# A change to a kernel

A Trainium2 kernel in raw Bass. Each change is traced through the code before it is run; then its result is given, and at the end why.

## The inputs

From the reference program:

~~~python
D_MODEL = 1024
BATCH = 1
SEQ = 512
DEPTH = 2
DEC_BATCH = 1
DEC_SEQ = 256
PAST_LEN = 128
N_MIXERS = 2
N_A = (DEPTH + 1) // 2
N_B = DEPTH // 2
CHUNK = 64
EPS = 1e-6
MLSTM_HEADS = 4
MLSTM_QK = D_MODEL // 2
MLSTM_V = D_MODEL
MLSTM_DK = MLSTM_QK // MLSTM_HEADS
MLSTM_DV = MLSTM_V // MLSTM_HEADS
MLSTM_IN = 2 * MLSTM_QK + 2 * MLSTM_V + 4 * MLSTM_HEADS
M_INIT = -1e30
GLA_HEADS = 4
GLA_K = D_MODEL // 2
GLA_V = D_MODEL
GLA_DK = GLA_K // GLA_HEADS
GLA_DV = GLA_V // GLA_HEADS
GLA_RANK = 16
GLA_TAU = 16.0
GLA_IN = 2 * GLA_K + 2 * GLA_V + 2 * GLA_RANK
D_FF = ((8 * D_MODEL // 3 + 255) // 256) * 256
kernel_name = "bidir_mlstm_gla_hybrid_encoder"
_drawn_inputs = setup_inputs
def setup_inputs(seed: int = 0) -> dict:
    key = jax.random.key(seed)
    ks = jax.random.split(key, 20)
    f32 = jnp.float32
    nrm = lambda k, s, sc: jax.random.normal(k, s, f32) * sc
    gate_offset = jnp.repeat(jnp.array([0.0, 3.0, 0.0, 3.0], f32), MLSTM_HEADS)
    return {
        "x_prompt": nrm(ks[0], (BATCH, SEQ, D_MODEL), 1.0),
        "x_sample": nrm(ks[1], (DEC_BATCH, DEC_SEQ, D_MODEL), 1.0),
        "norm_mix_g": 1.0 + nrm(ks[2], (DEPTH, D_MODEL), 0.02),
        "norm_ffn_g": 1.0 + nrm(ks[3], (DEPTH, D_MODEL), 0.02),
        "norm_final_g": 1.0 + nrm(ks[4], (D_MODEL,), 0.02),
        "mlstm_w_in": nrm(ks[5], (N_A, D_MODEL, MLSTM_IN), D_MODEL ** -0.5),
        "mlstm_b_gate": gate_offset + nrm(ks[6], (N_A, 4 * MLSTM_HEADS), 0.1),
        "mlstm_head_g": 1.0 + nrm(ks[7], (N_A, MLSTM_V), 0.02),
        "mlstm_w_out": nrm(ks[8], (N_A, MLSTM_V, D_MODEL), MLSTM_V ** -0.5),
        "gla_w_in": nrm(ks[9], (N_B, D_MODEL, GLA_IN), D_MODEL ** -0.5),
        "gla_w_a2": nrm(ks[10], (N_B, 2, GLA_RANK, GLA_K), GLA_RANK ** -0.5),
        "gla_b_a": nrm(ks[11], (N_B, 2, GLA_K), 0.1),
        "gla_head_g": 1.0 + nrm(ks[12], (N_B, GLA_V), 0.02),
        "gla_w_out": nrm(ks[13], (N_B, GLA_V, D_MODEL), GLA_V ** -0.5),
        "ffn_w_gu": nrm(ks[14], (DEPTH, D_MODEL, 2 * D_FF), D_MODEL ** -0.5),
        "ffn_w_down": nrm(ks[15], (DEPTH, D_FF, D_MODEL), D_FF ** -0.5),
    }
def setup_inputs(seed=0):
    import zlib
    import numpy as np
    out = dict(_drawn_inputs(seed))
    spreads = {}
    factors = {'norm_ffn_g': 2.774,
     'norm_final_g': 2.872,
     'mlstm_head_g': 3.997,
     'gla_b_a': 2.954,
     'gla_head_g': 6.312}
    for name, (base, spread) in spreads.items():
        noise = np.random.default_rng([zlib.crc32(name.encode()), seed]).standard_normal(out[name].shape)
        drawn = base * np.exp(spread * noise) if base else spread * noise
        out[name] = __import__('jax').numpy.asarray(drawn.astype(out[name].dtype))
    for name, factor in factors.items():
        out[name] = (out[name] * factor).astype(out[name].dtype)
    return out
~~~

## The kernel

This version passes the check below. Parts that the changes do not touch are left out, as marked.

~~~python
from contextlib import ExitStack
import concourse.bass as bass
from concourse import mybir
F32 = mybir.dt.float32
F32R = mybir.dt.float32r
ALU = mybir.AluOpType
ACT = mybir.ActivationFunctionType
P = 128
SEQS = (512, 256)
T = sum(SEQS)
HT = T // 2
TT = T // P
D = 1024
KC = D // P
NH = 4
DK = 128
DV = 256
QK = NH * DK
DFF = 2816
W = 256
EPS = 1e-6
M_INIT = -1e30
GLA_TAU = 16.0
RANK = 16
PIVOT = P // 2 - 1
BLOCKS = (8, 8, 6)
PAIRS = 25
PQ, PK, PV_, PO, POUT = 0, 1, 2, 4, 6
PGU, PDN = (8, 14, 20), (12, 18, 23)
FFP = sum(BLOCKS) // 2
NORM_S = (0, 32, 48, 80)
Y_S = (16, 64)
FIRST_T = (0, 0, 0, 0, 4, 4)
LAST_T = (3, 3, 3, 3, 5, 5)
OUTS = [(0, 0), (0, 1), (0, 2), (0, 3), (1, 3), (1, 2), (1, 1), (1, 0), (0, 4), (0, 5), (1, 5), (1, 4)]
PIECES = [[(0, j) for j in range(4)], [(1, j) for j in range(4)], [(0, 4), (0, 5), (1, 4), (1, 5)]]
UPD = ((0, 1, 2, 4), (3, 2, 1, 5))
TURN = (3, 2, 4, 7)
def span(d, j):
    if d == 0:
        return j * P, (LAST_T[j] + 1 - j) * P
    return FIRST_T[j] * P, (j + 1 - FIRST_T[j]) * P
def offsets():
    out, at = {}, [0, 0]
    for d in range(2):
        for j in range(TT):
            out[d, j] = at[d]
            at[d] += span(d, j)[1]
    assert at[0] == at[1]
    return out, at[0]
OFF, PW = offsets()
def build(nc, x_prompt, x_sample, norm_mix_g, norm_ffn_g, norm_final_g,
# ... lines 53 to 59 left out
    with ExitStack() as ctx:
        def sb(name, shape, dt=F32, to=ctx):
            return to.enter_context(nc.sbuf_tensor(name, shape, dt))
        def sem(name):
            return ctx.enter_context(nc.semaphore(name))
# ... lines 65 to 70 left out
            hs_g1 = sb("hs_g1", [P, TT, DV], F32, r)
            junk = sb("junk", [P, DV], F32, r)
        with ExitStack() as r:
            b0_sum = sb("b0_sum", [P, 2, T], F32, r)
        rstd = sb("rstd", [P, 2, HT])
        sq_sum = sb("sq_sum", [P, 2, HT])
        sq_new = sb("sq_new", [P, HT])
        with ExitStack() as r:
            rows_g = sb("rows_g", [96, T], F32R, r)
        rows = sb("rows", [64, T])
        ones = sb("ones", [P, P])
        ident = sb("ident", [P, P])
        with ExitStack() as r:
            vec_rows = sb("vec_rows", [64, P], F32, r)
            cols = sb("cols", [P, TT, 100], F32, r)
            gate_raw = sb("gate_raw", [P, KC, 2 * RANK], F32, r)
        w_a2 = sb("w_a2", [96, 2, QK], F32R)
        vec = sb("vec", [P, 64])
        gate_bias = sb("gate_bias", [P, 1])
        head_sq = sb("head_sq", [P, 2, TT])
        head_rstd = sb("head_rstd", [P, 2, TT])
# ... lines 92 to 98 left out
            hs_m = sb("hs_m", [P, 2, TT, DV], F32, r)
# ... lines 100 to 111 left out
        HR = 2 * T + TT * (DV + 1)
# ... lines 113 to 128 left out
                g_soft = sb("g_soft", [100, T], F32, r2)
                g_log = sb("g_log", [64, T], F32, r2)
                g_cum = sb("g_cum", [64, T], F32, r2)
# ... lines 132 to 137 left out
        bank = [ctx.enter_context(nc.psum_tensor(f"bank{i}", [P, 512], F32)) for i in range(8)]
# ... lines 139 to 151 left out
        consts = sem("consts")
# ... lines 153 to 155 left out
        taken = [sem(f"taken{s}") for s in range(2)]
# ... lines 157 to 169 left out
        hsq_done, hln_done, hrstd_done, hsn_done, tr_ready = (
            sem("hsq_done"), sem("hln_done"), sem("hrstd_done"), sem("hsn_done"), sem("tr_ready"))
# ... lines 172 to 176 left out
        a2_zero, a2_split, rows_hi = sem("a2_zero"), sem("a2_split"), sem("rows_hi")
# ... lines 178 to 186 left out
            def load_x(t):
                src = x_prompt[0, t * P:(t + 1) * P, :] if t < 4 else x_sample[0, (t - 4) * P:(t - 3) * P, :]
                sp.dma_start(xs[:, t, :], src).then_inc(x_loaded[t], 16)
# ... lines 190 to 197 left out
            def load_w(q, s, src, wait=True):
                if wait:
                    sp.wait_ge(w_lo_ready, 2 * q + s - 1)
                sp.dma_start(raw[s][:, 0:src.shape[1], :], src).then_inc(raw_loaded[s], 16)
# ... lines 202 to 243 left out
        def _(pe):
            def mm(out, lhsT, rhs, start, stop):
                return nc.tensor.matmul(out, lhsT, rhs, start=start, stop=stop)
            def group(out, wh, wl, rh, rl, half, kdim, before=None, k_from=0, last_k=True):
                for k in range(k_from, kdim):
                    if before is not None:
                        before(k)
                    r0, r1 = rh(k)[:, halves[half]], rl(k)[:, halves[half]]
                    mm(out, wh(k), r0, k == 0, False)
                    mm(out, wh(k), r1, False, False)
                    last = mm(out, wl(k), r0, False, k == kdim - 1 and last_k)
                return last
# ... lines 256 to 258 left out
            def tile_begin(q, s):
                pe.wait_ge(w_lo_ready, 2 * q + s + 1)
                pe.wait_ge(taken[s], 4 * q)
            def tile_group(s, g, parts, kdim, before=None):
                half, m = g // 2, g % 2
                cs = slice(m * P, (m + 1) * P)
                last = group(bank[4 * s + g][:, 0:HT], lambda k: w_hi[s][:, k, cs], lambda k: w_lo[s][:, k, cs],
                             *parts, half, kdim, before)
                last.then_inc(mm_done, 1)
                return last
            def tile_seq(q, s, parts, kdim, before=(None,) * 4, hook=None):
                hook = hook or {}
                tile_begin(q, s)
                for g in range(4):
                    last = tile_group(s, g, parts, kdim, before[g])
                    if g in hook:
                        hook[g]()
            def sum_squares(e, half):
                if e == 0:
                    pe.wait_ge(sq_acc, 8 * (half + 1))
                else:
                    pe.wait_ge(sq_acc, 16 * e + 14 + 2 * half)
                mm(bank[3 * half][:, 0:HT], ones[:, :], sq_sum[:, half, :], True, True).then_inc(ss_done, 1)
            def parts_of(e, half):
                def before(k):
                    pe.wait_ge(lo_ready, NORM_S[e] + 8 * half + k + 1)
                return before
            pe.wait_ge(consts, 4)
            pe.wait_ge(vec_loaded, 16 * 8)
            nc.tensor.transpose(bank[7][:, 0:64], vec_rows[:, :], ident[0:64, 0:64]).then_inc(vec_t, 1)
            def x_chunks(half):
                for t in range(3):
# ... lines 291 to 305 left out
            def mlstm(q0):
                q1 = q0 + POUT
                pe.wait_ge(taken[0], 4 * q1)
                pe.wait_ge(taken[1], 4 * q1)
                def scores(h):
                    if h:
                        pe.wait_ge(p_ready, 12 * h)
                    if h >= 2:
                        pe.wait_ge(ht_ready, Y_S[0] + 4 * (h - 1))
                    for j in range(TT):
                        first, last_t = FIRST_T[j] * P, (LAST_T[j] + 1) * P
                        out = bank[j][:, :] if j < 4 else bank[4][:, (j - 4) * 256:(j - 3) * 256]
                        mm(out, k_of[h][:, j * P:(j + 1) * P], q_of[h][:, first:last_t], True, True
                           ).then_inc(st_ready, 1)
                def maxima(h, piece):
                    n = 3 * h + piece
                    if n:
                        pe.wait_ge(exp_done, 4 * n)
                    for d, cs, at_c in ([(0, slice(0, 512), 0)], [(1, slice(0, 512), 0)],
                                        [(0, slice(512, T), 0), (1, slice(512, T), 256)])[piece]:
                        r = 32 * d + h
                        last = mm(bank[5][:, at_c:at_c + cs.stop - cs.start],
                                  ident[0:36, r:r + 1].to_broadcast([36, P]), rows[0:36, cs], True, True)
                    last.then_inc(cm_ready, 1)
                def output(h, i):
                    d, t = OUTS[i]
                    n = 12 * h + i
                    if n >= 2:
                        pe.wait_ge(fin_done, n - 1)
                    pe.wait_ge(p_ready, 12 * h + (t + 1 if i < 4 else 8 if i < 8 else 12))
                    js = range(FIRST_T[t], t + 1) if d == 0 else range(t, LAST_T[t] + 1)
                    for j in js:
                        at_c = OFF[d, j] + t * P - span(d, j)[0]
                        last = mm(bank[6 + n % 2][:, 0:DV + 1], decay[:, h % 2, d, at_c:at_c + P],
                                  v_all[:, h, j, :], j == js[0], j == js[-1])
                    last.then_inc(pv_ready, 1)
                def turn(h, g, b):
                    half, cc = g // 2, g % 2
                    pe.wait_ge(hsn_done, TT * (h + 1))
                    for t in range(3):
                        last = nc.tensor.transpose(bank[b][:, t * P:(t + 1) * P],
                                                   hs_m[:, h % 2, 3 * half + t, cc * P:(cc + 1) * P], ident[:, :])
                    last.then_inc(tr_ready, 1)
                pe.wait_ge(v_ones, 1)
                scores(0)
                for piece in range(3):
                    maxima(0, piece)
                for h in range(NH):
                    for i in range(12):
                        output(h, i)
                        if h + 1 < NH and i % 4 == 0:
                            maxima(h + 1, i // 4)
                        if h and i in (5, 9):
                            pe.wait_ge(p_ready, 12 * (h + 1))
                            turn(h - 1, (i - 5) // 2, (i - 5) // 2)
                            turn(h - 1, (i - 5) // 2 + 1, (i - 5) // 2 + 1)
                    if h + 1 < NH:
                        scores(h + 1)
                pe.wait_ge(ht_ready, Y_S[0] + 4 * (NH - 1))
                return lambda g: turn(NH - 1, g, 4 + g)
            def logit(h, d, half, b):
                mm(bank[b][:, 0:HT], w_a2[:, d, h * DK:(h + 1) * DK], rows_g[:, halves[half]], True, True
                   ).then_inc(z_ready, 1)
            def gla(q0):
                q1 = q0 + POUT
                pe.wait_ge(taken[0], 4 * q1)
                pe.wait_ge(taken[1], 4 * q1)
                def gate_logits(h):
                    if h >= 2:
                        pe.wait_ge(state_step, 8 * (h - 1))
                        pe.wait_ge(a_taken, 3 * (h - 1))
                        pe.wait_ge(kt_taken, 2 * (h - 1))
                        if h >= 3:
                            pe.wait_ge(ht_ready, Y_S[1] + 4 * (h - 2))
                    for d in range(2):
                        for half in range(2):
                            logit(h, d, half, 3 * d + half)
# ... lines 383 to 397 left out
                def keys_by_token(h, d):
                    if d == 0:
                        pe.wait_ge(z_taken, 4 * min(h + 2, NH))
                        if h >= 2:
                            pe.wait_ge(ht_ready, Y_S[1] + 4 * (h - 2) + 3)
                    if d == 1 and h:
                        pe.wait_ge(hsn_done, TT * (NH + h))
                    for i, t in enumerate(UPD[d]):
                        last = nc.tensor.transpose(bank[4 + 3 * d][:, i * P:(i + 1) * P],
                                                   ke[:, h % 2, d, t * P:(t + 1) * P], ident[:, :])
                    last.then_inc(kt_ready, 1)
                def updates(h, d):
                    pe.wait_ge(kt_taken, 2 * h + d + 1)
                    if d == 0 and h:
                        pe.wait_ge(hsn_done, TT * (NH + h - 1) + 4)
                    if d == 1:
                        pe.wait_ge(z_taken, 4 * min(h + 2, NH))
                        pe.wait_ge(state_step, 8 * h)
                    for i, t in enumerate(UPD[d]):
                        last = mm(bank[5 - 5 * d + i // 2][:, (i % 2) * DV:(i % 2 + 1) * DV], k_tok[:, d, i, :],
                                  v_all[:, h, t, 0:DV], True, True)
                        if i % 2:
                            last.then_inc(u_ready, 1)
# ... lines 421 to 438 left out
                def turn(h, g, b):
                    half, cc = g // 2, g % 2
                    pe.wait_ge(hsn_done, TT * (NH + h) + 3 * (half + 1))
                    for t in range(3):
                        last = nc.tensor.transpose(bank[b][:, t * P:(t + 1) * P],
                                                   hs_g[h % 2][:, 3 * half + t, cc * P:(cc + 1) * P], ident[:, :])
                    last.then_inc(tr_ready, 1)
# ... lines 446 to 476 left out
                def gates(half):
                    group(bank[4 + half][:, 0:HT], lambda k: g_hi[:, k, :], lambda k: g_lo[:, k, :],
                          *h_parts, half, KC, parts_of(e, half)).then_inc(gate_mm, 1)
# ... lines 480 to 525 left out
                def y_before(half):
                    def before(k):
                        pe.wait_ge(lo_ready, Y_S[L] + 4 * (k // 2) + 2 * half + k % 2 + 1)
                    return before
# ... lines 530 to 543 left out
                def first_sum(q, e):
                    pe.wait_ge(taken[0], 4 * (q + 1))
                    sum_squares(e, 0)
# ... lines 547 to 560 left out
                    def a_before(half):
                        def before(k):
                            pe.wait_ge(a_ready, f0 + 4 * (k // 2) + 2 * half + k % 2 + 1)
                        return before
# ... lines 565 to 576 left out
            for t in range(TT):
                for hf in range(2):
                    n = 2 * t + hf
                    pe.wait_ge(ht_ready, 96 + 8 * (t // 3) + 4 * hf + 4)
                    if n == 0:
                        pe.wait_ge(taken[1], 8 * PAIRS)
                    if t:
                        pe.wait_ge(fin_copied[hf], t)
# ... lines 585 to 589 left out
        def _(act):
            def split(q, s, wait=True):
                act.wait_ge(raw_loaded[s], 16 * (q + 1))
                if wait:
                    act.wait_ge(mm_done, 8 * q + (4 * s - 4))
                nc.scalar.copy(w_hi[s][:, :, :], raw[s][:, :, :]).then_inc(w_hi_ready, 1)
            def high(s, out):
                act.wait_ge(ht_ready, s + 1)
                nc.scalar.copy(out, ht[:, s % 4, :]).then_inc(hi_ready, 1)
            def log_exp_table():
                nc.scalar.preload_act_table_set("natural_log_exp_and_others")
            def norm(e):
                for half in range(2):
                    act.wait_ge(ss_done, 2 * e + half + 1)
                    nc.scalar.activation(rstd[:, half, :], bank[3 * half][:, 0:HT], ACT.Ln,
                                         bias=eps_col[:, 0:1], scale=1.0 / D).then_inc(ln_done, 1)
                    act.wait_ge(ln_done, 2 * e + half + 1)
                    nc.scalar.activation(rstd[:, half, :], rstd[:, half, :], ACT.Exp, scale=-0.5).then_inc(rstd_done, 1)
                    for c in range(KC if e < 4 else 0):
                        high(NORM_S[e] + 8 * half + c, h_hi[:, c, halves[half]])
            def y_high(L, h, g):
                high(Y_S[L] + 4 * h + g, y_hi[2 * h + g % 2][:, halves[g // 2]])
            def take(q, s, g):
                act.wait_ge(mm_done, 8 * q + (4 * s + g + 1))
                return bank[4 * s + g][:, 0:HT]
            def head_norm(L, h, hs, order, taken):
                for n, t in enumerate(order):
                    taken(t)
                    nc.scalar.activation(junk[:, :], hs[:, t, :], ACT.Square,
                                         accum_out=head_sq[:, h % 2, t:t + 1]).then_inc(hsq_done, 1)
                    act.wait_ge(hsq_done, TT * (NH * L + h) + n + 1)
                act.wait_ge(hsq_done, TT * (NH * L + h + 1))
                nc.scalar.activation(head_rstd[:, h % 2, :], head_sq[:, h % 2, :], ACT.Ln,
                                     bias=eps_col[:, 0:1], scale=1.0 / DV).then_inc(hln_done, 1)
                act.wait_ge(hln_done, NH * L + h + 1)
                nc.scalar.activation(head_rstd[:, h % 2, :], head_rstd[:, h % 2, :], ACT.Exp,
                                     scale=-0.5).then_inc(hrstd_done, 1)
            def mlstm():
                log_exp_table()
                act.wait_ge(cols_ready, 2)
                def decays(h, piece):
                    n = 3 * h + piece
                    act.wait_ge(cm_ready, n + 1)
                    if h >= 2:
                        act.wait_ge(pv_ready, 12 * (h - 1))
                    for d, j in PIECES[piece]:
                        t0, w = span(d, j)
                        c0 = t0 if piece < 2 else t0 - 512 + 256 * d
                        nc.scalar.activation(decay[:, h % 2, d, OFF[d, j]:OFF[d, j] + w], bank[5][:, c0:c0 + w],
                                             ACT.Exp, bias=cols[:, j, 32 * d + h:32 * d + h + 1],
                                             scale=-1.0).then_inc(exp_done, 1)
                for piece in range(3):
                    decays(0, piece)
                for h in range(NH):
                    if h + 1 < NH:
                        decays(h + 1, 0)
                        decays(h + 1, 1)
                    if h:
                        y_high(0, h - 1, 0)
                        y_high(0, h - 1, 1)
                    if h + 1 < NH:
                        decays(h + 1, 2)
                    if h:
                        y_high(0, h - 1, 2)
                        y_high(0, h - 1, 3)
                    order = (3, 2, 1, 0, 5, 4)
                    if h >= 2:
                        act.wait_ge(hsn_done, TT * (h - 1))
                    head_norm(0, h, hs_m[:, h % 2], order,
                              lambda t: act.wait_ge(fin_done, 12 * h + OUTS.index((1, t)) + 1))
                for g in range(4):
                    y_high(0, NH - 1, g)
            def softplus(h, d, part, z, out):
                n = 2 * h + d
                if part == 0:
                    act.wait_ge(z_taken, 2 * n + 2)
                    nc.scalar.activation(out, z, ACT.Abs).then_inc(z_abs, 1)
                else:
                    act.wait_ge(z_abs, n + 1)
                    nc.scalar.activation(out, out, ACT.Exp, scale=-1.0).then_inc(z_exp, 1)
                    act.wait_ge(z_exp, n + 1)
                    nc.scalar.activation(out, out, ACT.Ln, bias=ones[:, 0:1]).then_inc(z_ln, 1)
            def gla():
                def take_scores(h, g):
                    n = 3 * h + g
                    act.wait_ge(a_mm, n + 1)
                    if h:
                        act.wait_ge(o_mm, n - 2)
                    nc.scalar.copy(a_sb[:, g], bank[2 + g % 2][:, :]).then_inc(a_taken, 1)
                def take_keys(h, d):
                    n = 2 * h + d
                    act.wait_ge(kt_ready, n + 1)
                    if h:
                        act.wait_ge(u_ready, 2 * n - 2)
                    nc.scalar.copy(k_tok[:, d], bank[4 + 3 * d][:, :]).then_inc(kt_taken, 1)
# ... lines 685 to 698 left out
                def first_states(h, d):
                    n = 2 * h + d
                    if h and d == 0:
                        act.wait_ge(o_mm, 3 * h)
                    act.wait_ge(e_ready, 6 * h + 3 * d + 1)
                    for i in (0, 3):
                        act.wait_ge(u_ready, 2 * n + 1 + i // 2)
                        t = UPD[d][i]
                        nc.scalar.mul(s_piv[:, d, i, :], bank[5 - 5 * d + i // 2][:, (i % 2) * DV:(i % 2 + 1) * DV],
                                      step_exp[:, d, t - d:t - d + 1]).then_inc(first_state, 1)
# ... lines 709 to 792 left out
                def first_softplus(d):
                    for part in range(2):
                        softplus(0, d, part, ht[:, 0:2, :], ht[:, 2:4, :])
# ... lines 796 to 864 left out
        def _(dve):
            V = nc.vector
            def split(q, s):
                dve.wait_ge(w_hi_ready, 2 * q + s + 1)
                V.tensor_tensor(w_lo[s][:, :, :], raw[s][:, :, :], w_hi[s][:, :, :].bitcast(F32),
                                ALU.subtract).then_inc(w_lo_ready, 1)
            def ring(s):
                if s >= 4:
                    dve.wait_ge(lo_ready, s - 3)
            def norm_half(e, half):
                dve.wait_ge(rstd_done, 2 * e + half + 1)
                for c in range(KC):
                    if e < 4:
                        s = NORM_S[e] + 8 * half + c
                        ring(s)
                        out = ht[:, s % 4, :]
                    else:
                        out = y_fin[:, c, halves[half]]
                    V.scalar_tensor_tensor(out=out, in0=xT[:, c, halves[half]], scalar=gain[e][:, c:c + 1],
                                           in1=rstd[:, half, :], op0=ALU.mult, op1=ALU.mult).then_inc(ht_ready, 1)
            def add_residual(q, s, g, c):
                dve.wait_ge(mm_done, 8 * q + (4 * s + g + 1))
                dve.wait_ge(taken[s], 4 * q + g)
                hs = halves[g // 2]
                if isinstance(c, int):
                    x, src = xT[:, c, hs], bank[4 * s + g][:, 0:HT]
                else:
                    x = xT[:, bass.ds(c, 1), hs]
                    src = bank[4 * s + g][:, 0:HT].rearrange("p (a n) -> p a n", a=1)
                V.tensor_tensor(x, x, src, ALU.add).then_inc(taken[s], 1)
            def y_take(L, h, g, b):
                s = Y_S[L] + 4 * h + g
                c = 2 * h + g % 2
                dve.wait_ge(tr_ready, 16 * L + 4 * h + g + 1)
                ring(s)
                V.scalar_tensor_tensor(out=ht[:, s % 4, :], in0=bank[b][:, 0:HT], scalar=head_g[L][:, c:c + 1],
                                       in1=o_gate[:, c, halves[g // 2]], op0=ALU.mult,
                                       op1=ALU.mult).then_inc(ht_ready, 1)
            def mlstm():
                row = (lambda d, h: 32 * d + h)
                def weights(h, k, piece):
                    n = 12 * h + 4 * piece + k
                    d, j = PIECES[piece][k]
                    t0, w = span(d, j)
                    dve.wait_ge(mask_done, n + 1)
                    dve.wait_ge(st_ready, TT * h + (4 if piece < 2 else 6))
                    first = FIRST_T[j] * P
                    src = bank[j][:, t0 - first:t0 - first + w] if j < 4 else \
                        bank[4][:, (j - 4) * 256 + t0 - first:(j - 4) * 256 + t0 - first + w]
                    at_d = decay[:, h % 2, d, OFF[d, j]:OFF[d, j] + w]
                    V.tensor_tensor(at_d, at_d, src, ALU.mult).then_inc(p_ready, 1)
                def finish(h, i):
                    d, t = OUTS[i]
                    n = 12 * h + i
                    b = bank[6 + n % 2]
                    dve.wait_ge(pv_ready, n + 1)
                    if n:
                        dve.wait_ge(fin_done, n)
                    r = 64 + row(d, h)
                    V.tensor_scalar(den[:, 0:1], b[:, DV:DV + 1], -1.0, cols[:, t, r:r + 1], ALU.mult, ALU.max
                                    ).then_inc(den_step, 1)
                    dve.wait_ge(den_step, 3 * n + 1)
                    V.tensor_scalar(den[:, 0:1], b[:, DV:DV + 1], den[:, 0:1], None, ALU.max).then_inc(den_step, 1)
                    dve.wait_ge(den_step, 3 * n + 2)
                    V.reciprocal(den[:, 1:2], den[:, 0:1]).then_inc(den_step, 1)
                    dve.wait_ge(den_step, 3 * n + 3)
                    out = hs_m[:, h % 2, t, :]
                    if d == 0:
                        V.tensor_scalar(out, b[:, 0:DV], den[:, 1:2], None, ALU.mult).then_inc(fin_done, 1)
                    else:
                        V.scalar_tensor_tensor(out=out, in0=b[:, 0:DV], scalar=den[:, 1:2], in1=out,
                                               op0=ALU.mult, op1=ALU.add).then_inc(fin_done, 1)
                for h in range(NH):
                    for piece in range(3):
                        for k in range(4):
                            weights(h, k, piece)
                    for i in range(12):
                        finish(h, i)
                        if h and i in (5, 9):
                            for g in range((i - 5) // 2, (i - 5) // 2 + 2):
                                y_take(0, h - 1, g, g)
                for g in range(4):
                    y_take(0, NH - 1, g, 4 + g)
            def logits(h, d, banks, out):
                for half in range(2):
                    dve.wait_ge(z_ready, 4 * h + 2 * d + half + 1)
                    V.tensor_scalar(out[half], bank[banks[half]][:, 0:HT],
                                    b_a[:, 4 * d + h:4 * d + h + 1], None, ALU.add).then_inc(z_taken, 1)
            def log_gates(h, d, z, soft, sums):
                dve.wait_ge(z_ln, 2 * h + d + 1)
                V.scalar_tensor_tensor(out=soft, in0=z, scalar=0.0, in1=soft, op0=ALU.min, op1=ALU.subtract
                                       ).then_inc(lg_ready, 1)
                dve.wait_ge(lg_ready, 2 * h + d + 1)
                if h:
                    dve.wait_ge(e_ready, 6 * h)
                for t in range(TT):
                    lo = t * P
                    ts = slice(lo, lo + P) if d == 0 else slice(lo + P - 1, lo - 1 if t else None, -1)
                    V.tensor_tensor_scan(sums[:, ts], ones[:, :], soft[:, ts], 0.0,
                                         ALU.mult, ALU.add).then_inc(scanned, 1)
            def pivots(h, d, sums):
                dve.wait_ge(scanned, TT * (2 * h + d + 1))
# ... lines 967 to 982 left out
            def gla():
# ... lines 984 to 996 left out
                def sum_directions(h, g):
                    n = 3 * h + g
                    dve.wait_ge(a_masked, 2 * n + 2)
                    a = a_sb[:, g]
                    V.tensor_tensor(a[:, :, 0, :], a[:, :, 0, :], a[:, :, 1, :], ALU.add).then_inc(a_summed, 1)
                def take_outputs(h, g):
                    dve.wait_ge(hrstd_done, NH + 3 * h + g + 1)
                    if h >= 2:
                        dve.wait_ge(tr_ready, 16 + 4 * (h - 1))
                    for i in range(2):
                        t = 2 * g + i
                        V.tensor_scalar(hs_g[h % 2][:, t, :], bank[5 + g][:, i * DV:(i + 1) * DV],
                                        head_rstd[:, h % 2, t:t + 1], None, ALU.mult).then_inc(hsn_done, 1)
                def head_logits(h):
                    if h >= 2:
                        dve.wait_ge(kt_ready, 2 * (h - 1))
                    for d in range(2):
                        logits(h, d, (3 * d, 3 * d + 1), [ke[:, h % 2, d, hs] for hs in halves])
                head_logits(1)
                for d in range(2):
                    dve.wait_ge(e_ready, 3 * d + 3)
                    k_of_0 = ke[:, 0, d, :]
                    V.tensor_tensor(k_of_0, k_of_0, k_of[0], ALU.mult).then_inc(qk_ready, 1)
                for h in range(NH):
                    sl = (h + 1) % 2
# ... lines 1022 to 1040 left out
                    if h + 2 < NH:
                        head_logits(h + 2)
                    take_outputs(h, 0)
                    take_outputs(h, 1)
                take_outputs(NH - 1, 2)
                for g in range(4):
                    y_take(1, NH - 1, g, 4 + g)
            V.memset(ones[:, :], 1.0).then_inc(consts, 1)
            V.memset(eps_col[:, :], EPS).then_inc(consts, 1)
            dve.wait_ge(vec_t, 1)
            V.tensor_copy(vec[:, :], bank[7][:, 0:64]).then_inc(vec_ready, 1)
            dve.wait_ge(vec_ready, 1)
            for half in range(2):
                for c in range(KC):
                    j = 8 * half + c
                    dve.wait_ge(x_t, j + 1)
                    V.tensor_copy(xT[:, c, halves[half]], bank[j % 8][:, 0:HT]).then_inc(x_taken, 1)
                if half == 0:
                    split(0, 0)
                    for a in range(2):
# ... lines 1061 to 1063 left out
                        lo = g_lo[:, :, :].rearrange("p k (b a r) -> p k b a r", b=2, a=2)[:, :, :, a, 0:4]
                        V.tensor_tensor(lo, src, hi.bitcast(F32), ALU.subtract).then_inc(gw_lo, 1)
                    norm_half(0, 0)
            norm_half(0, 1)
            for L in range(2):
                q0 = PAIRS * L
                split(q0, 1)
                for half in range(2):
                    dve.wait_ge(gate_mm, 2 * L + half + 1)
                    if L == 0:
                        dve.wait_ge(bias_loaded, 64)
                        V.tensor_scalar(g_pre[0:100, halves[half]], bank[4 + half][0:100, 0:HT],
                                        gate_bias[0:100, 0:1], None, ALU.add).then_inc(gate_rows, 1)
                    else:
                        src, dst = bank[4 + half][:, 0:HT], rows_g[:, halves[half]]
                        V.tensor_copy(dst, src[0:96, :]).then_inc(rows_hi, 1)
                        dve.wait_ge(rows_hi, half + 1)
                        V.tensor_tensor(dst[64:96, :], src[64:96, :], dst[64:96, :].bitcast(F32), ALU.subtract
                                        ).then_inc(gate_rows, 1)
                split(q0 + 1, 0)
                split(q0 + 1, 1)
                split(q0 + 2, 0)
                if L == 0:
                    n = 0
                    def step(ins):
                        ins.then_inc(gate_dve, 1)
                    one = ones[0:36, 0:1]
# ... lines 1091 to 1097 left out
                            step(V.tensor_tensor_scan(g_cum[p, ts], ones[p, 0:1].to_broadcast([p.stop - p.start, b - a]),
                                                      g_log[p, ts], 0.0, ALU.mult, ALU.add))
                        dve.wait_ge(gate_dve, 3 if p.start == 0 else 5)
                    dve.wait_ge(gw_zero, 1)
                    step(V.tensor_tensor(g_cols[0:36, :], g_pre[0:36, :], g_cum[0:36, :], ALU.subtract))
                    dve.wait_ge(gate_dve, 6)
                    for p in (slice(0, 36), slice(32, 36)):
                        for a, b in ((0, SEQS[0]), (SEQS[0], T)):
                            ts = slice(a, b) if p.start == 0 else slice(b - 1, a - 1 if a else None, -1)
                            step(V.tensor_tensor_scan(rows[p, ts], ones[p, 0:1].to_broadcast([p.stop - p.start, b - a]),
                                                      g_cols[p, ts], M_INIT, ALU.mult, ALU.max))
                        dve.wait_ge(gate_dve, 8 if p.start == 0 else 10)
                    step(V.tensor_tensor(g_log[0:36, :], g_cum[0:36, :], rows[0:36, :], ALU.add))
                    V.memset(v_all[:, :, :, DV:DV + 1], 1.0).then_inc(v_ones, 1)
                def first_gates(d):
                    flat = ht[:, :, :].rearrange("p a n -> p (a n)")
                    log_gates(0, d, flat[:, 0:T], flat[:, T:2 * T], b0_sum[:, d, :])
                    pivots(0, d, b0_sum[:, d, :])
                if L == 1:
                    logits(0, 0, (3, 7), [ht[:, 0, :], ht[:, 1, :]])
                    first_gates(0)
                with dve.Fori(0, 2) as i:
# ... lines 1120 to 1134 left out
                def last_pair(q, c, e, more):
                    split(q, 1)
                    for g in range(4):
                        add_residual(q, 0, g, c + g % 2)
                    if more:
                        split(q + 1, 0)
                    for g in range(3):
                        add_residual(q, 1, g, c + 2 + g % 2)
                    norm_half(e, 0)
                    add_residual(q, 1, 3, c + 3)
                    norm_half(e, 1)
                def pair(q, c):
                    split(q, 1)
                    for g in range(4):
                        add_residual(q, 0, g, c + g % 2)
                    split(q + 1, 0)
                    for g in range(4):
                        add_residual(q, 1, g, c + (2 + g % 2))
                pair(q0 + POUT, 0)
                last_pair(q0 + POUT + 1, 4, 2 * L + 1, True)
                for b, nb in enumerate(BLOCKS):
# ... lines 1156 to 1173 left out
                    if L == 0 and b == 1:
                        dve.wait_ge(a2_split, 1)
                        w = w_a2[32:64, :, :]
                        V.tensor_tensor(w, w_a2_raw[32:64, :, :], w.bitcast(F32), ALU.subtract).then_inc(a2_split, 1)
                    if b < 2:
                        with dve.Fori(0, 2) as i:
# ... lines 1180 to 1187 left out
        def _(pool):
            G = nc.gpsimd
            sq_steps = [1]
            def square(src, first, half, n):
                if first:
                    G.tensor_tensor(sq_sum[:, half, :], src, src, ALU.mult).then_inc(sq_acc, 1)
                    return
                pool.wait_ge(sq_acc, n)
                G.tensor_tensor(sq_new[:, :], src, src, ALU.mult).then_inc(sq_mul, 1)
                sq_steps[0] += 1
                pool.wait_ge(sq_mul, sq_steps[0])
                G.tensor_tensor(sq_sum[:, half, :], sq_sum[:, half, :], sq_new[:, :], ALU.add).then_inc(sq_acc, 1)
            def low(s, out, hi):
                pool.wait_ge(hi_ready, s + 1)
                G.tensor_tensor(out, ht[:, s % 4, :], hi.bitcast(F32), ALU.subtract).then_inc(lo_ready, 1)
            def norm_low(e, half):
                for c in range(KC if e < 4 else 0):
                    low(NORM_S[e] + 8 * half + c, h_lo[:, c, halves[half]], h_hi[:, c, halves[half]])
            def y_low(L, h, g):
                c, hs = 2 * h + g % 2, halves[g // 2]
                low(Y_S[L] + 4 * h + g, y_lo[c][:, hs], y_hi[c][:, hs])
            def squares(q, e):
                for n in range(16):
                    i, s, g = n // 8, n // 4 % 2, n % 4
                    c = 4 * i + 2 * s + g % 2
                    if n == 15:
                        norm_low(e, 0)
                    if c == 0:
                        pool.wait_ge(ss_done, 2 * (e - 1) + g // 2 + 1)
                    pool.wait_ge(taken[s], 4 * (q + i) + g + 1)
                    square(xT[:, c, halves[g // 2]], c == 0, g // 2, 16 * e + n)
                norm_low(e, 1)
            def head_scale(L, h, hs, order):
                pool.wait_ge(hrstd_done, NH * L + h + 1)
                for t in order:
                    G.tensor_scalar(hs[:, t, :], hs[:, t, :], head_rstd[:, h % 2, t:t + 1], None, ALU.mult
                                    ).then_inc(hsn_done, 1)
            def causal(ap, d, tiles, done):
                sign = 1 if d == 0 else -1
                pat = [[sign, P]] if tiles == 1 else [[0, tiles], [sign, P]]
                G.affine_select(out=ap, in_=ap, pattern=pat, compare_op=ALU.is_ge, fill=0.0, base=0,
                                channel_multiplier=-sign).then_inc(done, 1)
            def mlstm():
                def masks(h, piece):
                    for k, (d, j) in enumerate(PIECES[piece]):
                        pool.wait_ge(exp_done, 12 * h + 4 * piece + k + 1)
                        c = OFF[d, j] + (0 if d == 0 else span(d, j)[1] - P)
                        causal(decay[:, h % 2, d, c:c + P], d, 1, mask_done)
                for piece in range(3):
                    masks(0, piece)
                for h in range(NH):
                    if h + 1 < NH:
                        masks(h + 1, 0)
                        masks(h + 1, 1)
                    if h:
                        y_low(0, h - 1, 0)
                        y_low(0, h - 1, 1)
                    if h + 1 < NH:
                        masks(h + 1, 2)
                    if h:
                        y_low(0, h - 1, 2)
                        y_low(0, h - 1, 3)
                    head_scale(0, h, hs_m[:, h % 2], range(TT))
                for g in range(4):
                    y_low(0, NH - 1, g)
            def gla():
                def scale_qk(h, d):
                    for i, (part, of) in enumerate(((qe, q_of), (ke, k_of))[:2 if h else 1]):
                        pool.wait_ge(e_ready, 6 * h + 3 * d + i + 2)
                        p = part[:, h % 2, d, :]
                        G.tensor_tensor(p, p, of[h], ALU.mult).then_inc(qk_ready, 1)
                def masks(h, g):
                    n = 3 * h + g
                    pool.wait_ge(a_taken, n + 1)
                    for d in range(2):
                        causal(a_sb[:, g, :, d, :], d, 2, a_masked)
                for d in range(2):
                    scale_qk(0, d)
                for h in range(NH):
                    for g in range(3):
                        masks(h, g)
                    if h + 1 < NH:
                        scale_qk(h + 1, 0)
                        scale_qk(h + 1, 1)
                    if h:
                        for g in range(4):
                            y_low(1, h - 1, g)
                for g in range(4):
                    y_low(1, NH - 1, g)
            G.memset(ident[:, :], 0.0).then_inc(sq_mul, 1)
            pool.wait_ge(sq_mul, 1)
            G.affine_select(out=ident[:, :], in_=ident[:, :], compare_op=ALU.not_equal, fill=1.0, base=0,
                            pattern=[[-1, P]], channel_multiplier=1).then_inc(consts, 1)
            G.memset(gate_bias[:, :], 0.0).then_inc(consts, 1)
            G.memset(den[:, :], 0.0).then_inc(a_ready, 4)
            G.memset(g_cols[:, :], 0.0)
            G.memset(g_hi[:, :, :].bitcast(mybir.dt.uint32), 0)
            G.memset(g_lo[:, :, :].bitcast(mybir.dt.uint32), 0).then_inc(gw_zero, 1)
            for half in range(2):
                for c in range(KC):
                    n = 8 * half + c
                    pool.wait_ge(x_taken, n + 1)
                    square(xT[:, c, halves[half]], c == 0, half, n)
                norm_low(0, half)
# ... lines 1292 to 1313 left out
_INS = ["x_prompt", "x_sample", "norm_mix_g", "norm_ffn_g", "norm_final_g", "mlstm_w_in", "mlstm_b_gate",
        "mlstm_head_g", "mlstm_w_out", "gla_w_in", "gla_w_a2", "gla_b_a", "gla_head_g", "gla_w_out",
        "ffn_w_gu", "ffn_w_down"]
_OUTS = [(1, SEQS[0], D), (1, SEQS[1], D)]
def kernel(**inputs):
# ... lines 1319 to 1323 left out
    for name in _INS:
        a = _np.ascontiguousarray(inputs[name])
        arrays[f"in_{name}_dram"] = a
        args.append(nc.dram_tensor(f"in_{name}_dram", a.shape, mybir.dt.from_np(a.dtype), kind="ExternalInput").ap())
    for i, shape in enumerate(_OUTS):
        args.append(nc.dram_tensor(f"out_{i}_dram", shape, F32, kind="ExternalOutput").ap())
# ... lines 1330 to 1333 left out
~~~

## The check

Each version is built for the chip and then run in the instruction-level simulator with its race detector on. The run must end, and the outputs must be finite and agree with the reference within bounds. A version can fail by a data race, a semaphore race, a deadlock, NaN or inf, wrong values, a read of memory that it has not written, or a refusal by the build. The simulator fills memory that was never written with NaN and refuses most reads of bytes that still belong to an earlier tile.

## Change 1, to the kernel above

~~~diff
--- before.py
+++ after.py
@@ -33,6 +33,7 @@
 FIRST_T = (0, 0, 0, 0, 4, 4)
 LAST_T = (3, 3, 3, 3, 5, 5)
 OUTS = [(0, 0), (0, 1), (0, 2), (0, 3), (1, 3), (1, 2), (1, 1), (1, 0), (0, 4), (0, 5), (1, 5), (1, 4)]
+TURN_AT, SCORES_AT = (4, 6), 8
 PIECES = [[(0, j) for j in range(4)], [(1, j) for j in range(4)], [(0, 4), (0, 5), (1, 4), (1, 5)]]
 UPD = ((0, 1, 2, 4), (3, 2, 1, 5))
 TURN = (3, 2, 4, 7)
@@ -77,7 +78,8 @@
         sq_new = sb("sq_new", [P, HT])
         with ExitStack() as r:
             rows_g = sb("rows_g", [96, T], F32R, r)
-        rows = sb("rows", [64, T])
+        rows_m = sb("rows_m", [100, T], F32R)
+        sel = sb("sel", [100, 36], F32R)
         ones = sb("ones", [P, P])
         ident = sb("ident", [P, P])
         with ExitStack() as r:
@@ -325,7 +327,7 @@
                                         [(0, slice(512, T), 0), (1, slice(512, T), 256)])[piece]:
                         r = 32 * d + h
                         last = mm(bank[5][:, at_c:at_c + cs.stop - cs.start],
-                                  ident[0:36, r:r + 1].to_broadcast([36, P]), rows[0:36, cs], True, True)
+                                  sel[:, r:r + 1].to_broadcast([100, P]), rows_m[:, cs], True, True)
                     last.then_inc(cm_ready, 1)
                 def output(h, i):
                     d, t = OUTS[i]
@@ -355,12 +357,12 @@
                         output(h, i)
                         if h + 1 < NH and i % 4 == 0:
                             maxima(h + 1, i // 4)
-                        if h and i in (5, 9):
+                        if h and i in TURN_AT:
                             pe.wait_ge(p_ready, 12 * (h + 1))
-                            turn(h - 1, (i - 5) // 2, (i - 5) // 2)
-                            turn(h - 1, (i - 5) // 2 + 1, (i - 5) // 2 + 1)
-                    if h + 1 < NH:
-                        scores(h + 1)
+                            for g in range(2):
+                                turn(h - 1, 2 * TURN_AT.index(i) + g, 2 * TURN_AT.index(i) + g)
+                        if h + 1 < NH and i == SCORES_AT:
+                            scores(h + 1)
                 pe.wait_ge(ht_ready, Y_S[0] + 4 * (NH - 1))
                 return lambda g: turn(NH - 1, g, 4 + g)
             def logit(h, d, half, b):
@@ -612,18 +614,22 @@
             def take(q, s, g):
                 act.wait_ge(mm_done, 8 * q + (4 * s + g + 1))
                 return bank[4 * s + g][:, 0:HT]
-            def head_norm(L, h, hs, order, taken):
+            def head_norm(h, hs, order, taken):
                 for n, t in enumerate(order):
                     taken(t)
+                    if n:
+                        act.wait_ge(hsq_done, TT * h + n)
                     nc.scalar.activation(junk[:, :], hs[:, t, :], ACT.Square,
                                          accum_out=head_sq[:, h % 2, t:t + 1]).then_inc(hsq_done, 1)
-                    act.wait_ge(hsq_done, TT * (NH * L + h) + n + 1)
-                act.wait_ge(hsq_done, TT * (NH * L + h + 1))
+                act.wait_ge(hsq_done, TT * (h + 1))
                 nc.scalar.activation(head_rstd[:, h % 2, :], head_sq[:, h % 2, :], ACT.Ln,
                                      bias=eps_col[:, 0:1], scale=1.0 / DV).then_inc(hln_done, 1)
-                act.wait_ge(hln_done, NH * L + h + 1)
+                act.wait_ge(hln_done, h + 1)
                 nc.scalar.activation(head_rstd[:, h % 2, :], head_rstd[:, h % 2, :], ACT.Exp,
                                      scale=-0.5).then_inc(hrstd_done, 1)
+                act.wait_ge(hrstd_done, h + 1)
+                for t in range(TT):
+                    nc.scalar.mul(hs[:, t, :], hs[:, t, :], head_rstd[:, h % 2, t:t + 1]).then_inc(hsn_done, 1)
             def mlstm():
                 log_exp_table()
                 act.wait_ge(cols_ready, 2)
@@ -653,9 +659,7 @@
                         y_high(0, h - 1, 2)
                         y_high(0, h - 1, 3)
                     order = (3, 2, 1, 0, 5, 4)
-                    if h >= 2:
-                        act.wait_ge(hsn_done, TT * (h - 1))
-                    head_norm(0, h, hs_m[:, h % 2], order,
+                    head_norm(h, hs_m[:, h % 2], order,
                               lambda t: act.wait_ge(fin_done, 12 * h + OUTS.index((1, t)) + 1))
                 for g in range(4):
                     y_high(0, NH - 1, g)
@@ -935,14 +939,17 @@
                         V.scalar_tensor_tensor(out=out, in0=b[:, 0:DV], scalar=den[:, 1:2], in1=out,
                                                op0=ALU.mult, op1=ALU.add).then_inc(fin_done, 1)
                 for h in range(NH):
-                    for piece in range(3):
+                    for piece in range(1 if h else 0, 3):
                         for k in range(4):
                             weights(h, k, piece)
                     for i in range(12):
                         finish(h, i)
-                        if h and i in (5, 9):
-                            for g in range((i - 5) // 2, (i - 5) // 2 + 2):
-                                y_take(0, h - 1, g, g)
+                        if h and i in TURN_AT:
+                            for g in range(2):
+                                y_take(0, h - 1, 2 * TURN_AT.index(i) + g, 2 * TURN_AT.index(i) + g)
+                        if h + 1 < NH and i == SCORES_AT + 1:
+                            for k in range(4):
+                                weights(h + 1, k, 0)
                 for g in range(4):
                     y_take(0, NH - 1, g, 4 + g)
             def logits(h, d, banks, out):
@@ -1047,6 +1054,8 @@
                     y_take(1, NH - 1, g, 4 + g)
             V.memset(ones[:, :], 1.0).then_inc(consts, 1)
             V.memset(eps_col[:, :], EPS).then_inc(consts, 1)
+            dve.wait_ge(consts, 4)
+            V.tensor_tensor(sel[:, :], ident[0:100, 0:36], ident[0:100, 64:100], ALU.add)
             dve.wait_ge(vec_t, 1)
             V.tensor_copy(vec[:, :], bank[7][:, 0:64]).then_inc(vec_ready, 1)
             dve.wait_ge(vec_ready, 1)
@@ -1077,7 +1086,7 @@
                     else:
                         src, dst = bank[4 + half][:, 0:HT], rows_g[:, halves[half]]
                         V.tensor_copy(dst, src[0:96, :]).then_inc(rows_hi, 1)
-                        dve.wait_ge(rows_hi, half + 1)
+                        dve.wait_ge(rows_hi, half + 3)
                         V.tensor_tensor(dst[64:96, :], src[64:96, :], dst[64:96, :].bitcast(F32), ALU.subtract
                                         ).then_inc(gate_rows, 1)
                 split(q0 + 1, 0)
@@ -1104,10 +1113,15 @@
                     for p in (slice(0, 36), slice(32, 36)):
                         for a, b in ((0, SEQS[0]), (SEQS[0], T)):
                             ts = slice(a, b) if p.start == 0 else slice(b - 1, a - 1 if a else None, -1)
-                            step(V.tensor_tensor_scan(rows[p, ts], ones[p, 0:1].to_broadcast([p.stop - p.start, b - a]),
+                            step(V.tensor_tensor_scan(g_soft[p, ts], ones[p, 0:1].to_broadcast([p.stop - p.start, b - a]),
                                                       g_cols[p, ts], M_INIT, ALU.mult, ALU.max))
                         dve.wait_ge(gate_dve, 8 if p.start == 0 else 10)
-                    step(V.tensor_tensor(g_log[0:36, :], g_cum[0:36, :], rows[0:36, :], ALU.add))
+                    step(V.tensor_tensor(g_log[0:36, :], g_cum[0:36, :], g_soft[0:36, :], ALU.add))
+                    V.memset(rows_m[32:64, :].bitcast(mybir.dt.uint32), 0).then_inc(rows_hi, 1)
+                    dve.wait_ge(rows_hi, 1)
+                    V.tensor_copy(rows_m[0:36, :], g_soft[0:36, :]).then_inc(rows_hi, 1)
+                    dve.wait_ge(rows_hi, 2)
+                    V.tensor_tensor(rows_m[64:100, :], g_soft[0:36, :], rows_m[0:36, :].bitcast(F32), ALU.subtract)
                     V.memset(v_all[:, :, :, DV:DV + 1], 1.0).then_inc(v_ones, 1)
                 def first_gates(d):
                     flat = ht[:, :, :].rearrange("p a n -> p (a n)")
@@ -1217,11 +1231,6 @@
                     pool.wait_ge(taken[s], 4 * (q + i) + g + 1)
                     square(xT[:, c, halves[g // 2]], c == 0, g // 2, 16 * e + n)
                 norm_low(e, 1)
-            def head_scale(L, h, hs, order):
-                pool.wait_ge(hrstd_done, NH * L + h + 1)
-                for t in order:
-                    G.tensor_scalar(hs[:, t, :], hs[:, t, :], head_rstd[:, h % 2, t:t + 1], None, ALU.mult
-                                    ).then_inc(hsn_done, 1)
             def causal(ap, d, tiles, done):
                 sign = 1 if d == 0 else -1
                 pat = [[sign, P]] if tiles == 1 else [[0, tiles], [sign, P]]
@@ -1247,7 +1256,6 @@
                     if h:
                         y_low(0, h - 1, 2)
                         y_low(0, h - 1, 3)
-                    head_scale(0, h, hs_m[:, h % 2], range(TT))
                 for g in range(4):
                     y_low(0, NH - 1, g)
             def gla():
~~~

### Trace

1. Inventory, in diff order.
 - New constants `TURN_AT`, `SCORES_AT`.
 - `rows` (fp32, 64 rows) becomes `rows_m` (F32R, 100 rows), plus `sel` [100, 36] F32R.
 - `maxima` multiplies `sel` with `rows_m` into bank 5.
 - PE: turns move to i = 4 and 6 (banks 0–3), `scores(h + 1)` to i = 8 (banks 0–4).
 - ACT: `head_norm` loses `L`, moves its `hsq_done` wait, and scales `hs_m` itself, incrementing `hsn_done`. The wait on `hsn_done` at h >= 2 goes.
 - DVE: piece 0 of head h+1 moves to i = 9, and `y_take` to 4 and 6.
 - DVE: `sel` is built at the start; `rows_hi` threshold is `half + 3`; scans write `g_soft`; `rows_m` gets zeros, high and low parts.
 - Pool: `head_scale` and its call go.

2. Contents of `sel`: `ident[0:100, 0:36] + ident[0:100, 64:100]` is one at p = r and p = 64 + r. For d=1, h=2, r = 34, the ones are at 34 and 98. The product is therefore `rows_m[34] + rows_m[98]`, high plus low of that row. Columns of `sel` hold zero at partitions 36–63, but NaN there would still spoil the sum. `V.memset(rows_m[32:64, :]...)` covers 32–63, the copy covers 0–35, and the subtraction covers 64–99. All 100 rows are written. Rows 4–31 come from `g_cols[0:36, :]`, the same source as the old `rows[0:36]`, so they stay as finite as before.

3. Legality. Both inputs of the `sel` add start at partition 0, and so do both of the low-part subtraction, whose output starts at 64 with 36 partitions. The Trainium skill's VectorE page warns of two SBUF inputs in different start quadrants; that does not arise. The memset starts at 32 and spans 32. The matmul has K=100, M=128 and at most 512 columns, one bank, with both operands F32R. The stationary operand has step 0, as the fp32 one had; whether F32R changes anything there the Trainium skill does not say. `logit` already uses F32R operands. The split leaves a residue far below fp32r's own rounding, so the exponents keep near-fp32 accuracy.

4. Order of the row writes. Scans end with `dve.wait_ge(gate_dve, 10)` before `g_soft` is read; the count is unchanged since the same steps increment. Memset gives `rows_hi` 1, waited; copy gives 2, waited; then the subtraction reads the high part. Layer 1 copies raise it to 3 and 4, and the waits are `half + 3` = 3 and 4. No earlier increment can meet them, as the first two are always already spent on the same engine.

5. Is the subtraction complete when PE reads? It has no increment; the next DVE instruction is `V.memset(v_all...).then_inc(v_ones, 1)`, and PE does `pe.wait_ge(v_ones, 1)` before `maxima(0, 0)`. The Trainium skill calls the VectorE queue strict FIFO, and says an op does not start until the previous pipe empties, while warning that this does not make a same-engine read safe. The reader here is PE, behind a later instruction's completion, so the order rests on in-order completion. `sel` stands far earlier on the queue and is covered by the same increment. Its own inputs are ready by `dve.wait_ge(consts, 4)`: two increments from DVE, two from Pool's `ident` and `gate_bias`, neither of which waits on DVE.

6. `g_soft[0:36]` as scan output: does it destroy something live? The softplus use lies in lines 1091–1097, left out, and precedes the scans on DVE. `g_cum` from the same stack is live nearly as long. The overlay layout itself is left out and is not guessed.

7. Scores early, h=0: at i=8 PE does `maxima(1, 2)`, then `scores(1)` waits `p_ready` 12. DVE has done all 12 weights of head 0 before `finish(0, 0)`. h=1: `scores(2)` waits `p_ready` 24 and `ht_ready` 16 + 4 = 20, the four `y_take(0, 0, g)`. They come at DVE i = 4 and 6, so banks 0–3 are free. h=2: `scores(3)` waits 36 and 24, equally met. Head 3 issues none.

8. Can the turns hit weights still reading? At h=1, i=4, `pe.wait_ge(p_ready, 24)` means every weight of head 1 is done. Piece 0 of head 2 could lift the count early, but counts 25–28 come only after DVE i=9, which follows the takes. Bank 0–3 reads and writes alternate in order.

9. Early weights, h=0 at DVE i=9: `weights(1, k, 0)` waits `mask_done` 13..16 and `st_ready` 6 + 4 = 10. Masks need `decays(1, 0)`, which needs `maxima(1, 0)` at PE i=0. The scores came at PE i=8, before output 9. Head 1 then runs `range(1, 3)`, pieces 1 and 2, total 24. In head 3 the guard `h + 1 < NH` stops it: total 48. Slot (h+1)%2 of `decay` was freed by `pv_ready, 12 * (h - 1)` inside `decays`.

10. Cycle test for h=1. PE i=4: `maxima(2, 1)` needs `decays(2, 0)` on ACT, after `head_norm` of head 0. Turn needs `hsn_done` 6, from the same place. ACT then does `decays(2, 1)`, and y_high 0, 1 after DVE's i=4 takes. PE i=6 turns, i=8 gives `maxima(2, 2)`, whose `exp_done` 28 comes from `decays(2, 1)`. It precedes the scores wait. ACT `decays(2, 2)`, y_high 2, 3, then `head_norm`. The ring waits of head 0's takes ask for `lo_ready` 13..16, all from the norm. For head 1's takes they ask for 17..20, Pool's `y_low` of head 0, which needs no later DVE step. No cycle closes.

11. ACT scaling: `Square` of each tile is waited through `hsq_done` TT*(h+1) before `mul` overwrites `hs`, and `hrstd_done` h+1 is waited before the scale is read. `junk` rewrites wait each predecessor; the first of a head follows last head's full wait.

12. The removed wait at h >= 2 guarded `head_rstd[:, h % 2]`. At h=2, the readers are ACT's muls of head 0. ACT has since passed `y_high(0, 0, 3)`, which waited `ht_ready`, behind `tr_ready`, behind PE's `hsn_done` 6. Thus those muls are complete. DVE's `finish(2, 0)` rewrites `hs_m` slot 0 after waiting `tr_ready` for head 0 as well.

13. Totals for GLA: `hsn_done` still reaches 24, `hrstd_done` 4, `hsq_done` 24. `take_outputs` waits from NH upward, and Pool's printed `gla` never calls `head_scale`. ACT's `output_norm` is left out. `sel` itself takes 144 bytes per partition.

14. Forecast: a pass. The riskiest new access is PE's read of `rows_m[64:100]`, closed by `pe.wait_ge(v_ones, 1)` with DVE's in-order completion. The residual risks are the step-0 F32R operand and the unseen overlay under `g_soft`.

Verdict before the run: it passes the check (chance of passing: 80 in 100).

### Result

The version passed the check.

## Why change 1 passed

A near version failed with a data race:

~~~text
RaceCondition: Single-core race (core 0)
WRITE(rows_m) without proper synchronization with prior op WRITE(rows_m) which is DVE instruction #57, but this WRITE is only synchronized with DVE instructions through #55.
Prior Instruction I-9302 : DVE Memset out=[dt.uint32@rows_m_set+24576:[[768, 32], [1, 768]]] mode=Const constant=0 
Current Instruction I-9303 : DVE TensorCopy out=[dt.float32r@rows_m_set:[[768, 36], [1, 768]]] in=[dt.float32@g_soft_set:[[768, 36], [1, 768]]]  update:S[rows_hi]++1
~~~

From that version to this one:

~~~diff
--- before.py
+++ after.py
@@ -1087,5 +1087,5 @@
                         src, dst = bank[4 + half][:, 0:HT], rows_g[:, halves[half]]
                         V.tensor_copy(dst, src[0:96, :]).then_inc(rows_hi, 1)
-                        dve.wait_ge(rows_hi, half + 2)
+                        dve.wait_ge(rows_hi, half + 3)
                         V.tensor_tensor(dst[64:96, :], src[64:96, :], dst[64:96, :].bitcast(F32), ALU.subtract
                                         ).then_inc(gate_rows, 1)
@@ -1118,7 +1118,8 @@
                         dve.wait_ge(gate_dve, 8 if p.start == 0 else 10)
                     step(V.tensor_tensor(g_log[0:36, :], g_cum[0:36, :], g_soft[0:36, :], ALU.add))
-                    V.memset(rows_m[32:64, :].bitcast(mybir.dt.uint32), 0)
+                    V.memset(rows_m[32:64, :].bitcast(mybir.dt.uint32), 0).then_inc(rows_hi, 1)
+                    dve.wait_ge(rows_hi, 1)
                     V.tensor_copy(rows_m[0:36, :], g_soft[0:36, :]).then_inc(rows_hi, 1)
-                    dve.wait_ge(rows_hi, 1)
+                    dve.wait_ge(rows_hi, 2)
                     V.tensor_tensor(rows_m[64:100, :], g_soft[0:36, :], rows_m[0:36, :].bitcast(F32), ALU.subtract)
                     V.memset(v_all[:, :, :, DV:DV + 1], 1.0).then_inc(v_ones, 1)
~~~

The easiest place to break is the filling of `rows_m`. `V.memset(rows_m[32:64, :]...)` writes partitions 32 to 63 and `V.tensor_copy(rows_m[0:36, :], g_soft[0:36, :])` writes 0 to 35, so both write 32 to 35, which include the direction-1 rows. The zeros must land first.

`.then_inc(rows_hi, 1)` on the memset and `dve.wait_ge(rows_hi, 1)` before the copy order them. The near version lacked that pair. Its message names the two writes, I-9302 (memset, offset 24576 = 32 rows of 768) and I-9303 (36 rows), and says the copy is synchronized only through #55 while the memset is #57.

The added increment moves the copy's own wait to 2 and the layer-1 waits to `half + 3`, which are 3 and 4.

The deciding rule: two overlapping writes on DVE need a wait or an explicit drain between them, and queue order does not count. The VectorE page's model of held instructions says otherwise for this pair on trn2. The memset's output starts in quadrant 1 and the copy's in quadrant 0, so the copy starts only after the memset has finished. Harm on a chip is therefore unlikely (not run).

The trace in hindsight. The forecast was right. Step 4 decided it: "Memset gives `rows_hi` 1, waited" is the order that the near version lacked, though steps 2 and 4 never say that the two writes share partitions 32 to 35, and step 14 ranked the PE read as riskiest instead.

Step 10 is false in "`maxima(2, 2)`, whose `exp_done` 28": n is 8, so the wait is for 32, the last count of `decays(2, 1)`; 28 belongs to `maxima(2, 1)`. No cycle arises with the right value.

Step 6 rested on the left-out overlay. The pass settles, for the checker, that overlay, the step-0 F32R operand and the PE read behind `v_ones`.

To carry over. When a buffer is filled by several VectorE writes whose partition ranges are rounded to legal starts, intersect the ranges and look for a semaphore wait or an explicit drain between each overlapping pair; if a wait adds an increment, recount every later threshold on the semaphore.
